# A change to a kernel

A Trainium2 kernel in raw Bass for eight cores. Each change is traced through the code before it is run; then its result is given, and at the end why.

## The inputs

From the reference program:

~~~python
D_MODEL = 1024
BATCH = 4
SEQ = 8192
DEPTH = 1
N_MEM = 256
EPS = 1e-6
MIX_WIDTH = D_MODEL
ATTN_WIDTH = MIX_WIDTH // 2
ATTN_HEAD_DIM = 64
ATTN_Q_HEADS = ATTN_WIDTH // ATTN_HEAD_DIM
ATTN_KV_HEADS = ATTN_Q_HEADS // 4
ATTN_KV_WIDTH = ATTN_KV_HEADS * ATTN_HEAD_DIM
WINDOW = 128
BLOCK = 128
HGRN_WIDTH = MIX_WIDTH - ATTN_WIDTH
HGRN_VAL_DIM = 128
HGRN_HEADS = HGRN_WIDTH // HGRN_VAL_DIM
HGRN_KEY_DIM = 128
HGRN_FDIM = HGRN_HEADS * HGRN_KEY_DIM
CHUNK = 64
IN_SPLITS = (ATTN_WIDTH, ATTN_KV_WIDTH, ATTN_KV_WIDTH, HGRN_FDIM, HGRN_FDIM, HGRN_WIDTH, HGRN_WIDTH)
IN_PROJ_WIDTH = sum(IN_SPLITS)
CA_HEADS = 4
CA_HEAD_DIM = D_MODEL // CA_HEADS
CA_WIDTH = CA_HEADS * CA_HEAD_DIM
D_FF = 2816
CONV_WIDTH = 3
def setup_inputs(seed: int = 0) -> dict:
    key = jax.random.key(seed)
    ks = jax.random.split(key, 24)
    f32 = jnp.float32
    def w(k, shape, fan_in):
        return jax.random.normal(k, shape, f32) * (fan_in ** -0.5)
    def gain(k, shape):
        return 1.0 + 0.01 * jax.random.normal(k, shape, f32)
    return {
        "x": jax.random.normal(ks[0], (BATCH, SEQ, D_MODEL), f32),
        "mem": jax.random.normal(ks[1], (BATCH, N_MEM, D_MODEL), f32),
        "mix_pre_norm": gain(ks[2], (DEPTH, D_MODEL)),
        "w_in": w(ks[3], (DEPTH, D_MODEL, IN_PROJ_WIDTH), D_MODEL),
        "attn_sinks": 0.5 * jax.random.normal(ks[4], (DEPTH, ATTN_Q_HEADS), f32),
        "hgrn_lb_logits": 0.1 * jax.random.normal(ks[5], (DEPTH + 1, HGRN_FDIM), f32),
        "hgrn_out_norm": gain(ks[6], (DEPTH, HGRN_VAL_DIM)),
        "w_out": w(ks[7], (DEPTH, MIX_WIDTH, D_MODEL), MIX_WIDTH),
        "mix_post_norm": gain(ks[8], (DEPTH, D_MODEL)),
        "ca_pre_norm": gain(ks[9], (DEPTH, D_MODEL)),
        "mem_norm": gain(ks[10], (DEPTH, D_MODEL)),
        "ca_wq": w(ks[11], (DEPTH, D_MODEL, CA_WIDTH), D_MODEL),
        "ca_wk": w(ks[12], (DEPTH, D_MODEL, CA_WIDTH), D_MODEL),
        "ca_wv": w(ks[13], (DEPTH, D_MODEL, CA_WIDTH), D_MODEL),
        "ca_wo": w(ks[14], (DEPTH, CA_WIDTH, D_MODEL), CA_WIDTH),
        "ca_post_norm": gain(ks[15], (DEPTH, D_MODEL)),
        "ffn_pre_norm": gain(ks[16], (DEPTH, D_MODEL)),
        "ffn_w_up": w(ks[17], (DEPTH, D_MODEL, 2 * D_FF), D_MODEL),
        "ffn_conv_w": w(ks[18], (DEPTH, CONV_WIDTH, 2 * D_FF), CONV_WIDTH),
        "ffn_conv_b": 0.01 * jax.random.normal(ks[19], (DEPTH, 2 * D_FF), f32),
        "ffn_w_down": w(ks[20], (DEPTH, D_FF, D_MODEL), D_FF),
        "ffn_post_norm": gain(ks[21], (DEPTH, D_MODEL)),
    }
~~~

## The kernel

This version passes the check below. Parts that the changes do not touch are left out, as marked.

~~~python
import numpy as np
from collections import deque
from contextlib import ExitStack
import concourse.bass as bass
import concourse.mybir as mybir
from concourse.bass_utils import run_bass_kernel_spmd
F32 = mybir.dt.float32
BF16 = mybir.dt.bfloat16
AF = mybir.ActivationFunctionType
ALU = mybir.AluOpType
AX = mybir.AxisListType
D = 1024
# ... lines 13 to 18 left out
RING = 8
NCB = 5
NPRE = 31
SIZES = [3, 4, 4, 4, 4, 4, 4, 4]
XBUF = 8
def slot_table():
    names = [f"ck{c}" for c in range(8)] + [f"cv{c}" for c in range(8)]
    names += [f"wq{c}" for c in range(8)] + [f"co{c}" for c in range(8)]
    names += [f"f{h}" for h in range(4)] + [f"i{s}" for s in range(4)] + ["k", "v"]
    names += [f"qh{h}" for h in range(4)] + [f"gh{h}" for h in range(4)] + [f"q{c}" for c in range(4)]
    names += [f"wo{n}{s}" for n in range(2) for s in range(4)]
    names += [f"up{c}" for c in range(2 * NPAIR)]
    names += [f"dn{n}_{s}" for n in range(2) for s in range(11)]
    return {n: i for i, n in enumerate(names)}
# ... lines 33 to 39 stand in the diff
    sub = W[rows][:, n * 512:(n + 1) * 512]
    return sub.reshape(2, 128, 512).transpose(1, 0, 2).reshape(128, 1024)
def build_wslots(inp):
    w_in = np.asarray(inp["w_in"][0], np.float32)
    ws = np.zeros((NSLOT, 128, 1024), np.float32)
    ar = np.arange(128)
    a64 = np.arange(64)
    for c in range(4):
        ws[SLOTS[f"q{c}"]] = _stationary(w_in, np.concatenate([c * 64 + a64, (c + 4) * 64 + a64]))
    ws[SLOTS["k"]] = _stationary(w_in, 512 + ar)
    ws[SLOTS["v"]] = _stationary(w_in, 640 + ar)
    for h in range(4):
        ws[SLOTS[f"qh{h}"]] = _stationary(w_in, 768 + h * 128 + ar)
        ws[SLOTS[f"f{h}"]] = _stationary(w_in, 1280 + h * 128 + ar)
        ws[SLOTS[f"gh{h}"]] = _stationary(w_in, 2304 + h * 128 + ar)
    for s in range(4):
        ws[SLOTS[f"i{s}"]] = _moving(w_in[:, 1792:2304], slice(s * 256, s * 256 + 256), 0)
    w_out = np.asarray(inp["w_out"][0], np.float32)
    rows = np.concatenate([np.concatenate([c * 64 + a64, (c + 4) * 64 + a64]) for c in range(4)] + [512 + np.arange(512)])
    dn = np.asarray(inp["ffn_w_down"][0], np.float32)
    for n in range(2):
        for s in range(4):
            ws[SLOTS[f"wo{n}{s}"]] = _moving(w_out, rows[s * 256:s * 256 + 256], n)
        for s in range(11):
            ws[SLOTS[f"dn{n}_{s}"]] = _moving(dn, slice(s * 256, s * 256 + 256), n)
    cq = np.asarray(inp["ca_wq"][0], np.float32)
    ck = np.asarray(inp["ca_wk"][0], np.float32)
    cv = np.asarray(inp["ca_wv"][0], np.float32)
    co = np.asarray(inp["ca_wo"][0], np.float32)
    for c in range(8):
        ws[SLOTS[f"ck{c}"]] = _stationary(ck, c * 128 + ar)
        ws[SLOTS[f"cv{c}"]] = _stationary(cv, c * 128 + ar)
        ws[SLOTS[f"wq{c}"]] = cq[:, c * 128:(c + 1) * 128].T
        ws[SLOTS[f"co{c}"]] = co[c * 128:(c + 1) * 128]
    up = np.asarray(inp["ffn_w_up"][0], np.float32)
    for c in range(2 * NPAIR):
        ws[SLOTS[f"up{c}"]] = _stationary(up, c * 128 + ar)
    return ws
# ... lines 78 to 114 left out
class Signal:
    def __init__(self, nc, es, name):
        self.sem = es.enter_context(nc.semaphore(name))
        self.n = 0
        self.at = {}
    def up(self, key, by=1):
        self.n += by
        self.at[key] = self.n
        return by
    def due(self, key):
        return self.sem, self.at[key]
class Waits:
# ... lines 127 to 129 left out
    def wait_ge(self, sig, key):
        v = sig.at[key]
        if self.seen.get(id(sig), 0) < v:
            self.seen[id(sig)] = v
            self.e.wait_ge(sig.sem, v)
    def due(self, sig, key):
        self.seen[id(sig)] = max(self.seen.get(id(sig), 0), sig.at[key])
        return sig.due(key)
class Banks:
# ... lines 139 to 144 left out
    def take(self, key, sig, done):
        bank, free = self.free.popleft()
        self.free.append((bank, (sig, done)))
# ... lines 148 to 152 left out
    def then_inc(self, sem, by=1):
        return self
# ... lines 155 to 164 left out
def weave(a, b, lead=1.0):
    ta, tb = sum(c for c, _ in a) or 1, sum(c for c, _ in b) or 1
    out, i, j, pa, pb = [], 0, 0, 0.0, 0.0
    while i < len(a) or j < len(b):
        if j >= len(b) or (i < len(a) and pa / ta <= lead * pb / tb):
            pa += a[i][0]
            out.append(a[i])
            i += 1
        else:
            pb += b[j][0]
            out.append(b[j])
            j += 1
    return out
def front(g, nblk):
# ... lines 179 to 189 left out
    s += [(0, ("PRa", g, 0)), (0, ("PRa", g, 1)), (40 * n, ("IV", g)), (0, ("PRb", g, 0))]
    s += [(8 * n, ("Q", g, c)) for c in range(4)] + [(8 * n, ("K", g)), (0, ("PRb", g, 1))]
    S1, H1, S2, H2, H3, H4 = (lambda b, m=m, c=c: (c, (m, g, b)) for m, c in (
        ("S1", 8), ("H1", 4), ("S2", 9), ("H2", 2), ("H3", 4), ("H4", 1)))
    N2, T2, C2, N3, T3 = (lambda b, m=m, c=c: (c, (m, g, b)) for m, c in (
        ("N2", 0), ("T2", 4), ("C2", 4), ("N3", 0), ("T3", 4)))
    W, C1, C3 = (lambda p, m=m: (16 * min(2, nblk), (m, g, p)) for m in ("W", "C1", "C3"))
    roll = (0, ("ROLL", g))
    if nblk == 1:
        s += [S1(0), H1(0), S2(0), H2(0), roll, H3(0), H4(0), W(0), N2(0), T2(0), C1(0), C2(0), C3(0), N3(0), T3(0)]
        return s
    s += [S1(0), H1(0), S2(0), H2(0), S1(1), H1(1), H3(0), H4(0), S2(1), H2(1), S1(2), H1(2), H3(1), H4(1),
          S2(2), H2(2), W(0), S1(3), H1(3), H3(2), H4(2), N2(0), N2(1), S2(3), H2(3), roll, T2(0), T2(1), H3(3), H4(3),
          C1(0), W(1), C2(0), C2(1), N2(2), N2(3), C3(0), T2(2), T2(3), C1(1), N3(0), C2(2), N3(1), C2(3),
          T3(0), T3(1), C3(1), N3(2), N3(3), T3(2), T3(3)]
    return s
# ... lines 206 to 212 stand in the diff
            s += [(0, ("XL", g + 1, b)) for b in range(NB)]
    for n in range(2):
# ... lines 215 to 221 stand in the diff
        if p:
# ... lines 223 to 228 stand in the diff
            for i in range(m):
                pre.append((4, ("PT", p + 1, i)))
                if i == 0 and m > 3:
                    pre.append((0, ("PN", p + 1, 3)))
    for i in range(SIZES[-1]):
        pre += [(2, ("PK", len(SIZES) - 1, i)), (2, ("PU", len(SIZES) - 1, i))]
    pre.append((0, ("YI",)))
    ca = [(0, ("MN", 0)), (0, ("MN", 1)), (4, ("MT", 0)), (4, ("MT", 1))]
# ... lines 237 to 243 stand in the diff
    for g in range(nmain):
        f = ffn(g, g + 1 >= nmain)
        if g + 1 < nmain:
            k = f.index((16, ("U", g, 4)))
            steps += [(0, ("COR", g))] + f[:k] + weave(front(g + 1, NB), f[k:], 1.08)
        else:
            steps += [(0, ("COR", g))] + f
    return [s for _, s in steps]
def build_program(TH):
    nmain = TH // 512
    nc = bass.Bass("TRN2", target_bir_lowering=False)
    xp = nc.dram_tensor("xp", [NPRE, 128, D], F32, kind="ExternalInput").ap()
    xm = nc.dram_tensor("xm", [1 + 4 * nmain, 128, D], F32, kind="ExternalInput").ap()
    mem = nc.dram_tensor("mem", [2, 128, D], F32, kind="ExternalInput").ap()
    ws = nc.dram_tensor("wslots", [NSLOT, 128, 1024], F32, kind="ExternalInput").ap()
    vecs_d = nc.dram_tensor("vecs", [128, NVEC], F32, kind="ExternalInput").ap()
    gains_d = nc.dram_tensor("gains", [6, 128, D], F32, kind="ExternalInput").ap()
# ... lines 261 to 263 left out
    wb = nc.dram_tensor("wb", [NSLOT + 16, 128, 1024], BF16, kind="Internal").ap()
    es = ExitStack()
    def sb(shape, dt, name):
        return es.enter_context(nc.sbuf_tensor("t_" + name, list(shape), dt))
    X = [sb([128, D], F32, f"X{i}") for i in range(XBUF)]
# ... lines 269 to 290 left out
    ring = [sb([128, 1024], BF16, f"ring{i}") for i in range(RING)]
# ... lines 292 to 318 left out
    MIXPRE, FFNPRE, MIXPOST, CAPOST, FFNPOST = gain
# ... lines 320 to 325 left out
    pw = aT[:].rearrange("p j n -> p (j n)")[:, 0:10240].rearrange("p (s n) -> p s n", n=1024)
    PW = {"f": 0, "i": 4, "k": 8, "v": 9}
    KmT = qT[:].rearrange("p a n -> p (a n)").rearrange("p (c m) -> p c m", m=256)
    kp = [kt, qs]
    vt = [vtok, gs]
    front_banks = Banks([es.enter_context(nc.psum_tensor(f"fbank{i}", [128, 512], F32)) for i in range(3)])
    ffn_all = [es.enter_context(nc.psum_tensor(f"ubank{i}", [128, 512], F32)) for i in range(4)]
    ffn_banks = Banks(ffn_all[:3])
    UB = ffn_all[3]
    tbank = Banks([es.enter_context(nc.psum_tensor("tbank", [128, 1024], BF16))])
    anybank = ffn_all[0]
    tany = tbank.first[0]
# ... lines 338 to 360 stand in the diff
    def xid(g, b):
        return NPRE + (0 if g < 0 else 1 + 4 * g + b)
    def pid(p, b):
        return sum(SIZES[:p]) + b
    def pair(g, p):
        return [0] if g < 0 else [2 * p, 2 * p + 1]
    def numbered():
        n = 0
        for s in steps:
            keys = {"PN": 1, "MN": 1, "N1": 1, "N2": 1, "N3": 1}.get(s[0], 0)
            if keys:
                order[s] = n
                n += 1
            elif s[0] == "C1":
# ... lines 375 to 380 left out
    TURN = {"PN": "PT", "MN": "MT", "N1": "T1", "N2": "T2", "N3": "T3", "P": "C2"}
# ... lines 382 to 387 left out
    for s in steps:
        if s[0] == "U":
            npairs[s[1], s[2]] = len(npairs)
    pair_of = {i: s for s, i in npairs.items()}
    gelu_of = {}
    for g in range(nmain):
        done = 0
        for s in steps:
            if s[0] == "G" and s[1] == g:
                for j in range(done, s[2] + 1):
                    gelu_of[g, j] = s[2]
                done = s[2] + 1
# ... lines 400 to 405 stand in the diff
        def weights(name):
# ... lines 407 to 418 stand in the diff
                if i == 0 and free:
                    m._wait_ge(*free)
            m.then_inc(mm.sem, mm.up(key))
        def turn(key, src, n, ready, sig, done):
            t, free = tbank.take(key, sig, done)
            W.wait_ge(*ready)
            for k in range(n):
                m = e.transpose(t[:, k * 128:(k + 1) * 128], src(k), ident[:])
                if k == 0 and free:
                    m._wait_ge(*free)
            m.then_inc(mm.sem, mm.up(key))
# ... lines 430 to 437 left out
        def pn(*a):
            pass
        def pt(p, b):
            turn_tile(("PT", p, b), ("PN", p, b))
        def pkv():
            W.wait_ge(dve, ("PT", 0, 0))
            b, free = front_banks.take(("PK0",), act, ("PK0",))
            W.wait_ge(pwin, "pw")
            group(b[:, 0:128], [(pw[:, PW["k"], k * 128:(k + 1) * 128], hT[:, k, 0:128]) for k in range(8)], ("PK0",), free)
            b, free = front_banks.take(("PV0",), dve, ("PV0",))
# ... lines 448 to 453 stand in the diff
        def pi(p, b):
            o, free = front_banks.take(("PI", p, b), act, ("PI", p, b))
            group(o[:], [(hT[:, k, b * 128:(b + 1) * 128], pw[:, PW["i"] + k // 2, (k % 2) * 512:(k % 2 + 1) * 512])
                         for k in range(8)], ("PI", p, b), free)
        def pk(p, b):
            turn(("PK", p, b), lambda h: kp[p % 2][:, h, b * 128:(b + 1) * 128], 4, (dve, ("kp", p, 3)), act, ("PK", p, b))
        def pu(p, b):
            W.wait_ge(act, ("PK", p, b))
            W.wait_ge(act, ("PI", p, b))
            for h in range(4):
                m = e.matmul(UB[:, h * 128:(h + 1) * 128], ktok[b % 2][:, h * 128:(h + 1) * 128],
                             vt[p % 2][:, b, h * 128:(h + 1) * 128], start=p == 0 and b == 0 and h == 0,
                             stop=p == len(SIZES) - 1 and b == SIZES[p] - 1 and h == 3, skip_group_check=True)
            m.then_inc(mm.sem, mm.up(("PU", p, b)))
# ... lines 468 to 471 left out
        def ck(c, m="CK", name="ck"):
# ... lines 473 to 477 left out
        def cv(c):
            ck(c, "CV", "cv")
        def af(h):
            ww = [weights(f"wq{2 * h + d}") for d in range(2)]
# ... lines 482 to 511 left out
        def iv(g):
# ... lines 513 to 521 left out
            used(*[j for _, j in ii], jv)
# ... lines 523 to 526 left out
        def s1(g, b):
# ... lines 528 to 530 left out
            for i, mk in enumerate((mp, mask[0])):
                pb = []
                for v in range(2):
                    o, free = front_banks.take(("S1", g, b, i, v), act, ("S1", g, b, i, v))
                    pb.append(o)
# ... lines 536 to 574 left out
        def h2(g, b):
            W.wait_ge(act, ("H1", g, b))
            W.wait_ge(act, (g, "i", b))
            o, free = front_banks.take(("U", g, b), dve, ("Y", g, b))
# ... lines 579 to 583 left out
            m.then_inc(mm.sem, mm.up(("U", g, b)))
# ... lines 585 to 615 left out
        def w(g, p):
# ... lines 617 to 619 left out
            rows(g, "W", p, lambda n, s: f"wo{n}{s}",
# ... lines 621 to 623 left out
        def c1(g, p):
            W.wait_ge(dve, ("T2", g, pair(g, p)[-1]))
            rows(g, "C1", p, lambda n, s: f"A{n}{s}", lambda b, c: hTc[b % 2][:, c, :], act)
        def c2(g, b):
            turn_tile(("C2", g, b), ("P", g, b))
        def c3(g, p):
            W.wait_ge(dve, ("C2", g, pair(g, p)[-1]))
            rows(g, "C3", p, lambda n, s: f"B{n}{s}", lambda b, c: hTc[b % 2][:, c, :], dve)
        def t3(g, b):
            turn_tile(("T3", g, b), ("N3", g, b))
        def uh_(j):
            ww = [weights(f"up{c}") for c in (j, NPAIR + j)]
            W.wait_ge(dve, ("T3", -1, 0))
            o, free = ffn_banks.take(("UH", j), act, ("UH", j))
            for i, (w_, _) in enumerate(ww):
# ... lines 639 to 645 left out
        def u(g, j):
            W.wait_ge(dve, ("T3", g, NB - 1))
            for c in (j, NPAIR + j):
                w_, jw = weights(f"up{c}")
                o, free = ffn_banks.take(("U", g, "ffn", c), dve, ("tap2", g, c))
                group(o[:], [(w_[:, k_ * 128:(k_ + 1) * 128], hTf[:, k_, :]) for k_ in range(8)], ("U", g, "ffn", c), free)
                used(jw)
        def d(g, n, s):
            if s == 0:
                at["d"] = [ffn_banks.take(("D", g, n, b), dve, ("DE", g, n, b)) for b in range(NB)]
            w_, j = weights(f"dn{n}_{s}")
            for i in range(2):
                W.wait_ge(pool, ("aT", g, 2 * s + i))
                for b, (o, free) in enumerate(at["d"]):
# ... lines 660 to 668 left out
        W.wait_ge(masks_in, "masks")
        W.wait_ge(dve, "ones")
        W.wait_ge(act, "esink")
        does = {"PT": pt, "PKV": pkv, "PF": pf, "PI": pi, "PK": pk, "PU": pu, "YI": yi, "MT": mt, "CK": ck, "CV": cv,
                "AF": af, "BF": bf, "T1": t1_, "F": f, "QH": qh, "GH": gh, "IV": iv, "Q": q, "K": k, "S1": s1, "S2": s2,
                "H1": h1, "H2": h2, "H3": h3, "H4": h4, "W": w, "T2": t2, "C1": c1, "C2": c2, "C3": c3, "T3": t3,
                "UH": uh_, "U": u, "D": d}
        for i, s in enumerate(steps):
            at["step"] = i
            if s[0] in does:
                does[s[0]](*s[1:])
    def scalar(e):
        W = Waits(e)
# ... lines 682 to 692 left out
        def square(bank, key, accum):
# ... lines 694 to 696 left out
            squares.append(("ss", *key))
# ... lines 698 to 701 left out
        def fb(key):
            return front_banks.of.get(key, anybank)
        def ub(key):
            return ffn_banks.of.get(key, anybank)
        def pn(p, b):
            i = pid(p, b)
            W.wait_ge(xin[i % XBUF], i)
            norm(("PN", p, b), X[i % XBUF][:])
        def pkv():
            from_bank(kT[:, 0:128], fb(("PK0",))[:, 0:128], AF.Copy, ("PK0",), ("PK0",))
        def pf(p, h):
            N = SIZES[p] * 128
# ... lines 714 to 716 left out
        def pi(p, b):
            if p > 1 and b < SIZES[p - 2]:
                W.wait_ge(mm, ("PU", p - 2, b))
            from_bank(vt[p % 2][:, b, :], fb(("PI", p, b))[:], AF.Copy, ("PI", p, b), ("PI", p, b))
        def pk(p, b):
# ... lines 722 to 724 left out
            elif p:
                W.wait_ge(mm, ("PU", p - 1, SIZES[p - 1] - 1))
            from_bank(ktok[b % 2][:], tany[:, 0:512], AF.Copy, ("PK", p, b), ("PK", p, b))
        def mn(i):
            W.wait_ge(memin, "mem")
            norm(("MN", i), tpost[:, i, :])
        def ck(c):
# ... lines 732 to 741 left out
        def bf(h):
            for n in range(2):
                for mh in range(2):
                    W.wait_ge(folded, "A1")
                    from_bank(stage[:, 4 * n + h, mh * 512:(mh + 1) * 512], ub(("BF", h, n, mh))[:], AF.Copy,
                              ("BF", h, n, mh), ("BF", h, n, mh))
        def n1(g, b):
            i = xid(g, b)
            W.wait_ge(xin[i % XBUF], i)
            norm(("N1", g, b), X[i % XBUF][:])
        def f(g, h):
            if g < 0:
                W.wait_ge(dve, ("kp", len(SIZES) - 1, 3))
# ... lines 755 to 758 left out
        def qh(g, h):
            N = nblk(g) * 128
            if g < 0:
                W.wait_ge(mm, ("PK", len(SIZES) - 1, SIZES[-1] - 1))
# ... lines 763 to 765 left out
        def gh(g, h):
            N = nblk(g) * 128
            if g < 0:
                W.wait_ge(mm, ("PU", len(SIZES) - 1, SIZES[-1] - 1))
# ... lines 770 to 778 left out
        def iv(g):
            for b in range(nblk(g)):
                if g < 0:
                    W.wait_ge(mm, ("PU", len(SIZES) - 1, SIZES[-1] - 1))
# ... lines 783 to 785 left out
        def prb(g, hp):
# ... lines 787 to 789 left out
            if g >= 0:
                W.wait_ge(dve, ("X", g - 1, "C3", nblk(g - 1) - 1))
# ... lines 792 to 801 left out
        def k(g):
            N = nblk(g) * 128
            if g >= 0:
                W.wait_ge(pool, ("ROLL", g - 1))
# ... lines 806 to 821 left out
        def h1(g, b):
            if b > 1:
                W.wait_ge(mm, ("U", g, b - 2))
# ... lines 825 to 842 left out
        def post(g, tag, p):
            o = 8 if tag == "C3" else 0
# ... lines 845 to 856 left out
        def n2(g, b):
            W.wait_ge(dve, ("X", g, "W", b))
            norm(("N2", g, b), X[xid(g, b) % XBUF][:])
        def c1(g, p):
            if p or g >= 0:
                W.wait_ge(dve, ("P", g, pair(g, p - 1)[-1]) if p else ("P", g - 1, nblk(g - 1) - 1))
            for n in range(2):
                for b in pair(g, p):
                    for i in range(2):
                        hh = 2 * n + i
                        e.activation(out=P[:, b % 2, hh * 256:(hh + 1) * 256], in_=fb(("C1", g, b, n))[:, i * 256:(i + 1) * 256],
                                     func=AF.Exp, scale=1.0 / 16.0, bias=nmx[:, b % 2, hh:hh + 1],
                                     accum_out=den[:, b % 2, hh:hh + 1])._wait_ge(*W.due(dve, ("nmx", g, b, n))).then_inc(
                                         act.sem, act.up(("C1", g, b, n)))
        def c3(g, p):
            post(g, "C3", p)
        def n3(g, b):
            W.wait_ge(dve, ("X", g, "C3", b))
            norm(("N3", g, b), X[xid(g, b) % XBUF][:])
        def uh_(j):
# ... lines 877 to 883 stand in the diff
            if i >= NCB:
                W.wait_ge(pool, ("aT", *pair_of[i - NCB]))
            if j == 0:
                W.wait_ge(pool, ("COR", g))
            for a, c in enumerate((j, NPAIR + j)):
                key = ("U", g, "ffn", c)
                from_bank(cbuf[:, i % NCB, a, :], ub(key)[:], AF.Identity, key, ("c0", g, c),
                          bias=vecs[:, V_CB + c:V_CB + c + 1], scale=vecs[:, V_CW + 88 + c:V_CW + 88 + c + 1])
                from_bank(uh[:, c, :], ub(key)[:, 510:512], AF.Copy, key, ("u", g, c))
        def gelu(g, k_):
            for j in batch[g, k_]:
                c = cbuf[:, npairs[g, j] % NCB, 0, :]
                e.activation(out=c, in_=c, func=AF.Gelu_apprx_tanh)._wait_ge(*W.due(pool, ("cor", g, j))).then_inc(
                    act.sem, act.up(("gelu", g, j)))
        def de(g, n):
            for b in range(NB):
                square(ub(("D", g, n, b))[:], ("D", g, n, b), fs[:, n, b:b + 1])
        def fp(g):
            e.activation(out=fs[:, 3, :], in_=fs[:, 2, :], func=AF.Ln, bias=EPS, scale=1.0 / D)._wait_ge(
                *W.due(dve, ("sum", "D", g))).then_inc(act.sem, act.up(("ln", "D", g)))
            e.activation(out=fs[:, 4, :], in_=fs[:, 3, :], func=AF.Exp, scale=-0.5)._wait_ge(
                *W.due(act, ("ln", "D", g))).then_inc(act.sem, act.up(("rs", "D", g)))
        W.wait_ge(cin, "rest")
        e.activation(out=esink[:], in_=cbuf[0:2, 0, 0, :], func=AF.Exp).then_inc(act.sem, act.up("esink"))
        e.activation(out=lbt, in_=lbt, func=AF.Exp)._wait_ge(*W.due(dve, "lbt")).then_inc(act.sem, act.up("lb1"))
        e.activation(out=lbt, in_=lbt, func=AF.Ln, bias=1.0, scale=1.0)._wait_ge(*W.due(act, "lb1")).then_inc(
            act.sem, act.up("lb2"))
        e.activation(out=lbt, in_=lbt, func=AF.Exp, scale=-1.0)._wait_ge(*W.due(act, "lb2")).then_inc(act.sem, act.up("lb3"))
# ... lines 912 to 918 stand in the diff
    def vector(e):
        W = Waits(e)
        def fb(key):
            return front_banks.of.get(key, anybank)
        def ub(key):
            return ffn_banks.of.get(key, anybank)
        def from_bank(o, bank, key, done):
            e.tensor_copy(o, bank)._wait_ge(*W.due(mm, key)).then_inc(dve.sem, dve.up(done))
        def norm(key, x, gain_):
            c = order[key] % 32
            t = hr[order[key] % 3]
            before = tile_before(key)
            if before:
                W.wait_ge(mm, before)
            if gain_ is None:
                e.tensor_scalar(t[:], x, st[:, 2, c:c + 1], None, ALU.mult)._wait_ge(*W.due(act, key)).then_inc(
                    dve.sem, dve.up(key))
            else:
                e.scalar_tensor_tensor(t[:], x, st[:, 2, c:c + 1], gain_[:], ALU.mult, ALU.mult)._wait_ge(
                    *W.due(act, key)).then_inc(dve.sem, dve.up(key))
# ... lines 939 to 944 stand in the diff
                W.wait_ge(mm, ("PI", p - 1, SIZES[p - 1] - 1))
            turned_to(hT[:, :, b * 128:(b + 1) * 128], ("PT", p, b))
        def pkv():
            from_bank(Vw[:, 0, :], fb(("PV0",))[:, 0:128], ("PV0",), ("PV0",))
        def pf(p, h):
            N = SIZES[p] * 128
            if p == 0:
                e.memset(bb[:, h, 0:1], 1.0).then_inc(dve.sem, dve.up(("W0", p, h)))
            else:
                M = SIZES[p - 1] * 128
                e.tensor_copy(bb[:, h, 0:1], bb[:, h, M:M + 1])._wait_ge(*W.due(dve, ("kp", p - 1, h))).then_inc(
# ... lines 956 to 961 left out
            if p > 1:
                W.wait_ge(mm, ("PK", p - 2, SIZES[p - 2] - 1))
            e.scalar_tensor_tensor(kp[p % 2][:, h, :N], th[:, h, :N], -1.0, bb[:, h, 0:N], ALU.add, ALU.mult)._wait_ge(
                *W.due(dve, ("scan", p, h))).then_inc(dve.sem, dve.up(("kp", p, h)))
        def yi():
            W.wait_ge(mm, ("PU", len(SIZES) - 1, SIZES[-1] - 1))
            e.tensor_copy(Y[:], UB[:].rearrange("p (h v) -> p h v", v=128)).then_inc(dve.sem, dve.up(("YI",)))
        def mn(i):
            W.wait_ge(memgain, "mem")
# ... lines 971 to 973 left out
        def n1(g, b):
            norm(("N1", g, b), X[xid(g, b) % XBUF][:], MIXPRE)
        def t1_(g, b):
            if g < 0:
                W.wait_ge(mm, ("PI", len(SIZES) - 1, SIZES[-1] - 1))
# ... lines 979 to 996 left out
        def iv(g):
            for b in range(nblk(g)):
                if g >= 0:
                    W.wait_ge(pool, ("ROLL", g - 1))
                from_bank(Vw[:, b + 1, :], fb((g, "v", b))[:, 0:128], (g, "v", b), (g, "v", b))
        def prb(g, hp):
# ... lines 1003 to 1036 left out
        def h2(g, b):
# ... lines 1038 to 1048 left out
            e.tensor_tensor(Y[:], fb(("U", g, b))[:].rearrange("p (h v) -> p h v", v=128), z3, ALU.add)._wait_ge(
                *W.due(mm, ("U", g, b))).then_inc(dve.sem, dve.up(("Y", g, b)))
# ... lines 1051 to 1057 left out
        def post(g, tag, p, gain_):
            o = 8 if tag == "C3" else 0
# ... lines 1060 to 1069 left out
            for b in pair(g, p):
                x = X[xid(g, b) % XBUF]
# ... lines 1072 to 1076 left out
        def n2(g, b):
            norm(("N2", g, b), X[xid(g, b) % XBUF][:], None)
        def t2(g, b):
            if g >= 0 and b < 2:
                W.wait_ge(mm, ("C3", g - 1, nblk(g - 1) - 1, 1))
            elif b > 1:
                W.wait_ge(mm, ("C3", g, b - 2, 1))
            turned_to(hTc[b % 2][:], ("T2", g, b))
        def c1(g, p):
            for n in range(2):
                for b in pair(g, p):
                    key = ("C1", g, b, n)
# ... lines 1089 to 1093 left out
            for b in pair(g, p):
# ... lines 1095 to 1099 left out
                e.reciprocal(rd[:, b % 2, :], den[:, b % 2, :])._wait_ge(*W.due(act, ("C1", g, b, 1))).then_inc(
# ... lines 1101 to 1104 left out
        def c2(g, b):
            W.wait_ge(mm, ("C1", g, b, 1))
            turned_to(hTc[b % 2][:], ("C2", g, b))
        def c3(g, p):
            post(g, "C3", p, CAPOST)
        def n3(g, b):
            norm(("N3", g, b), X[xid(g, b) % XBUF][:], FFNPRE)
        def t3_(g, b):
            if g < 0:
                W.wait_ge(mm, ("BF", 3, 1, 1))
            elif g == 0:
                W.wait_ge(mm, ("UH", NPAIR - 1))
# ... lines 1117 to 1123 stand in the diff
                cc = cbuf[:, i % NCB, a, :]
                e.scalar_tensor_tensor(cc[:, 1:512], o[:, 0:511], vecs[:, V_CW + 44 + c:V_CW + 44 + c + 1], cc[:, 1:512],
                                       ALU.mult, ALU.add)._wait_ge(*W.due(act, ("u", g, c))).then_inc(
                                           dve.sem, dve.up(("tap1", g, c)))
                e.scalar_tensor_tensor(cc[:, 2:512], o[:, 0:510], vecs[:, V_CW + c:V_CW + c + 1], cc[:, 2:512],
                                       ALU.mult, ALU.add)._wait_ge(*W.due(dve, ("tap1", g, c))).then_inc(
                                           dve.sem, dve.up(("tap2", g, c)))
        def de(g, n):
            h = slice(n * 512, (n + 1) * 512)
            W.wait_ge(pool, ("aT", g, NPAIR - 1))
            for b in range(NB):
                e.tensor_tensor(tD[:, b, n, :], ub(("D", g, n, b))[:], FFNPOST[:, h], ALU.mult)._wait_ge(
                    *W.due(act, ("ss", "D", g, n, b))).then_inc(dve.sem, dve.up(("DE", g, n, b)))
        def fp(g):
            e.tensor_tensor(fs[:, 2, :], fs[:, 0, :], fs[:, 1, :], ALU.add).then_inc(dve.sem, dve.up(("sum", "D", g)))
            W.wait_ge(dve, ("DE", g, 1, NB - 1))
            for b in range(NB):
                x = X[xid(g, b) % XBUF]
# ... lines 1142 to 1145 left out
        e.memset(rmask[:], 1.0).then_inc(dve.sem, dve.up("ones"))
        e.memset(rmask[:].rearrange("p (c t) -> p c t", t=128)[:, :, 0:1], 0.0)._wait_ge(*W.due(dve, "ones")).then_inc(
            dve.sem, dve.up("ones"))
        e.memset(dK[:, :, 0:1], 1.0).then_inc(dve.sem, dve.up("ones"))
        W.wait_ge(cin, "rest")
        e.tensor_tensor(lbt, vecs[:, V_LB + 4:V_LB + 8], vecs[:, V_LB:V_LB + 4], ALU.subtract).then_inc(
            dve.sem, dve.up("lbt"))
        W.wait_ge(act, "lb3")
        e.tensor_scalar(lbA, lbt, 0.5, 0.5, ALU.mult, ALU.add).then_inc(dve.sem, dve.up("lb"))
        e.tensor_scalar(lbB, lbt, -0.5, 0.5, ALU.mult, ALU.add).then_inc(dve.sem, dve.up("lb"))
        e.tensor_scalar(nB, lbB, -float(128 ** -0.5), None, ALU.mult)._wait_ge(*W.due(dve, "lb")).then_inc(
# ... lines 1157 to 1163 stand in the diff
    def gpsimd(e):
        W = Waits(e)
        def roll(g):
            n = nblk(g)
            W.wait_ge(mm, ("S2", g, n - 1))
            e.tensor_copy(kT[:, 0:128], kT[:, n * 128:(n + 1) * 128]).then_inc(pool.sem, pool.up(("rollk", g)))
            e.tensor_copy(Vw[:, 0, :], Vw[:, n, :]).then_inc(pool.sem, pool.up(("ROLL", g)))
        def prb(g, hp):
            if hp == 0:
                if g >= 0:
                    W.wait_ge(dve, ("gv", g - 1, 1))
                    e.tensor_copy(dK[:, :, 0:1], dK[:, :, nblk(g - 1):nblk(g - 1) + 1]).then_inc(
                        pool.sem, pool.up(("dK0", g)))
                else:
                    pool.at["dK0", g] = pool.n
        def corr(g):
            W.wait_ge(act, ("u", g - 1, 2 * NPAIR - 1) if g else ("UH", NPAIR - 1))
            if g:
                W.wait_ge(pool, ("cor", g - 1, NPAIR - 1))
            w0 = vecs[:, V_CW:V_CW + 44]
            w1 = vecs[:, V_CW + 44:V_CW + 88]
            e.tensor_tensor(cot[:, :, 0], uh[:, :, 0], w0, ALU.mult).then_inc(pool.sem, pool.up(("cot", g)))
            e.tensor_tensor(cot[:, :, 1], uh[:, :, 1], w1, ALU.mult).then_inc(pool.sem, pool.up(("cot", g)))
# ... lines 1187 to 1193 stand in the diff
                cc = cbuf[:, i % NCB, a, 0:2]
                e.tensor_tensor(cc, cc, cor[:, c, :], ALU.add)._wait_ge(*W.due(dve, ("tap2", g, c))).then_inc(
                    pool.sem, pool.up(("cor", g, j)))
        def gelu(g, k_):
            if g:
                W.wait_ge(mm, ("D", g - 1, 1, NB - 1))
            else:
                W.wait_ge(mm, ("PI", len(SIZES) - 1, SIZES[-1] - 1))
            for j in batch[g, k_]:
                i = npairs[g, j] % NCB
                e.tensor_tensor(aT[:, j, :], cbuf[:, i, 0, :], cbuf[:, i, 1, :], ALU.mult)._wait_ge(
                    *W.due(act, ("gelu", g, j))).then_inc(pool.sem, pool.up(("aT", g, j)))
        def fp(g):
            for b in range(NB):
                i = xid(g, b)
                W.wait_ge(dve, ("X", g, "D", b))
                e.dma_start(out=out[4 * g + b], in_=X[i % XBUF][:]).then_inc(xout[i % XBUF].sem, xout[i % XBUF].up(i, 16))
        e.dma_start(out=ident[:], in_=cst_d[0]).then_inc(masks_in.sem, masks_in.up("masks", 16))
        for i in range(4):
# ... lines 1213 to 1242 stand in the diff
            e.dma_start(out=X[i % XBUF][:], in_=src).then_inc(xin[i % XBUF].sem, xin[i % XBUF].up(i, 16))
        def pn(p, b):
            i = pid(p, b) + XBUF
            if i <= NPRE + NB:
                load(i, xp[i] if i < NPRE else xm[i - NPRE], dve, ("PN", p, b))
        def xl(g, b):
            i = xid(g, b)
            if g > 1:
                load(i, xm[i - NPRE], xout[i % XBUF], i - XBUF)
            elif i - XBUF < NPRE:
                load(i, xm[i - NPRE], dve, ("PN", len(SIZES) - 1, i - XBUF - sum(SIZES[:-1])))
            else:
                load(i, xm[i - NPRE], dve, ("N3", -1, 0))
        def stored(name, n, key):
            W.wait_ge(act, key)
            i = FOLD[f"{name}{n}0"]
            e.dma_start(out=wb[i:i + 4].rearrange("s p n -> p s n"), in_=stage[:, 4 * n:4 * n + 4, :]).then_inc(
                folded.sem, folded.up(f"{name}{n}", 16))
        def af(h):
            if h % 2:
                stored("A", h // 2, ("AF", h, 3))
        def bf(h):
            if h == 3:
                stored("B", 0, ("BF", h, 0, 1))
                stored("B", 1, ("BF", h, 1, 1))
# ... lines 1268 to 1275 stand in the diff
        e.dma_start(out=FFNPOST[:], in_=gains_d[5]).then_inc(memgain.sem, memgain.up("mem", 16))
# ... lines 1277 to 1286 stand in the diff
            e.wait_ge(o.sem, o.n if o.n else 1)
    for program in (tensor, scalar, vector, gpsimd, sync):
        program(Count())
    for s in signals:
        s.n = 0
        s.at = dict(s.at)
    for b in (front_banks, ffn_banks, tbank):
        b.restart()
    block = es.enter_context(nc.Block())
    block.tensor(tensor)
    block.scalar(scalar)
# ... lines 1298 to 1300 left out
    es.close()
    return nc
def run_cores(inputs, trace=False):
    x = np.asarray(inputs["x"], np.float32)
    mem = np.asarray(inputs["mem"], np.float32)
    B, T, _ = x.shape
    TH = T // 2
    ws = build_wslots(inputs)
# ... lines 1309 to 1312 left out
    for c in range(2 * B):
# ... lines 1314 to 1318 left out
        xp = np.ascontiguousarray(xs[:128 * NPRE][::-1]).reshape(NPRE, 128, D)
        xm = np.ascontiguousarray(xs[128 * NPRE:]).reshape(-1, 128, D)
        cst, sk = build_cst(half, sinks)
        in_maps.append({"xp": xp, "xm": xm, "mem": np.ascontiguousarray(mem[b]).reshape(2, 128, D), "wslots": ws,
# ... lines 1323 to 1329 left out
def kernel(**inputs):
    out, _ = run_cores(inputs)
    return out
~~~

## The check

Each version is built for the chip and then run in the instruction-level simulator with its race detector on. The run must end, and the outputs must be finite and agree with the reference within bounds. A version can fail by a data race, a semaphore race, a deadlock, NaN or inf, wrong values, a read of memory that it has not written, or a refusal by the build. The simulator fills memory that was never written with NaN and refuses most reads of bytes that still belong to an earlier tile. The race detector takes semaphore waits and drains, with what follows from them, as order. Queue order serves between TensorE's matmuls and transposes, except in the row-tile case below; on another engine it does not order a compute instruction's write after an earlier compute instruction's read, whatever the distance. It also counts as data races, when nothing orders them, two engines on one PSUM bank and 32-partition quadrant, reads included; two matmuls from different row tiles of one tiling mode into one bank and quadrant; and two Pool instructions in which different Q7 cores both read or both write the same 16 partitions, the cores being counted from each operand's start partition. A wait on an engine's compute instruction covers its earlier compute instructions. Most reads of SBUF or PSUM bytes last written under another tensor's name are refused, padding included.

## Change 1, to the kernel above

~~~diff
--- before.py
+++ after.py
@@ -33,7 +33,8 @@
 SLOTS = slot_table()
 NSLOT = len(SLOTS)
 FOLD = {f"{m}{n}{s}": NSLOT + i for i, (m, n, s) in enumerate((m, n, s) for m in "AB" for n in range(2) for s in range(4))}
-CAST = [("ck", 0, 16), ("wq", 16, 32), ("in", 32, 54), ("wo", 54, 62), ("up0", 62, 84), ("up1", 84, 106), ("dn", 106, 128)]
+ONCE = SLOTS["f0"]
+CAST = range(SLOTS["f0"], SLOTS["up0"], 2)
 def _stationary(W, cols):
     return W[:, cols].reshape(8, 128, 128).transpose(1, 0, 2).reshape(128, 1024)
 def _moving(W, rows, n):
@@ -206,7 +207,7 @@
 def ffn(g, last):
     s = []
     for j in range(NPAIR):
-        s.append((16, ("U", g, j)))
+        s += [(16, ("U", g, j)), (0, ("V", g, j))]
         if j % 3 == 2 or j == NPAIR - 1:
             s.append((0, ("G", g, j)))
         if j == 2 and g and not last:
@@ -215,7 +216,7 @@
         s += [(8, ("D", g, n, q)) for q in range(11)] + [(0, ("DE", g, n))]
     return s + [(0, ("FP", g))]
 def plan(nmain):
-    pre = [(0, ("PN", 0, b)) for b in range(SIZES[0])] + [(4, ("PT", 0, b)) for b in range(SIZES[0])] + [(3, ("PKV",))]
+    pre = [(0, ("PN", 0, b)) for b in range(SIZES[0])] + [(4, ("PT", 0, b)) for b in range(SIZES[0])]
     for p, n in enumerate(SIZES):
         a = [(2 * n, ("PF", p, h)) for h in range(4)] + [(8, ("PI", p, b)) for b in range(n)]
         b = []
@@ -223,6 +224,8 @@
             for i in range(SIZES[p - 1]):
                 b += [(2, ("PK", p - 1, i)), (2, ("PU", p - 1, i))]
         pre += weave(b, a, 1.1)
+        if p == 0:
+            pre.append((3, ("PKV",)))
         if p + 1 < len(SIZES):
             m = SIZES[p + 1]
             pre += [(0, ("PN", p + 1, i)) for i in range(3)]
@@ -237,7 +240,8 @@
     ca += [(4, ("CK", c)) for c in range(8)] + [(4, ("CV", c)) for c in range(8)]
     ca += [(8, ("AF", h)) for h in range(4)] + [(8, ("BF", h)) for h in range(4)]
     k = next(i for i, (_, s) in enumerate(pre) if s == ("PF", 1, 0))
-    steps = pre[:k] + weave(ca, pre[k:], 1.15)
+    cast = [(1, ("CAST", i)) for i in CAST]
+    steps = pre[:k] + weave(cast, weave(ca, pre[k:], 1.15), 1.1)
     steps += front(-1, 1)
     steps += [(0, ("XL", 1, b)) for b in range(NB)]
     steps += weave([(16, ("UH", j)) for j in range(NPAIR)], front(0, NB), 1.1)
@@ -338,23 +342,28 @@
     cin = Signal(nc, es, "constants_in")
     masks_in = Signal(nc, es, "masks_in")
     memin = Signal(nc, es, "mem_in")
+    pregain = Signal(nc, es, "mix_pre_gain_in")
     memgain = Signal(nc, es, "mem_gain_in")
     postgain = Signal(nc, es, "ffn_post_gain_in")
-    pwin = Signal(nc, es, "prefix_weights_in")
-    cast = {n: Signal(nc, es, f"cast_{n}") for n, _, _ in CAST}
+    pwf = Signal(nc, es, "prefix_gate_weights_in")
+    pwin = Signal(nc, es, "prefix_other_weights_in")
+    cast = Signal(nc, es, "mixer_weights_cast")
     folded = Signal(nc, es, "folded_stored")
     win = [Signal(nc, es, f"weights_in{i}") for i in range(RING)]
+    back = [Signal(nc, es, f"weights_kept{i}") for i in range(RING)]
     xin = [Signal(nc, es, f"x_in{i}") for i in range(XBUF)]
     xout = [Signal(nc, es, f"x_out{i}") for i in range(XBUF)]
     mm = Signal(nc, es, "matmuls_done")
     act = Signal(nc, es, "scalar_wrote")
     dve = Signal(nc, es, "vector_wrote")
     pool = Signal(nc, es, "gpsimd_wrote")
-    signals = [cin, masks_in, memin, memgain, postgain, pwin, *cast.values(), folded, *win, *xin, *xout, mm, act, dve, pool]
+    signals = [cin, masks_in, memin, pregain, memgain, postgain, pwf, pwin, cast, folded, *win, *back, *xin, *xout, mm, act, dve, pool]
     for s in signals:
         s.at = Table()
     steps = plan(nmain)
     stream = []
+    first_use = {}
+    last_use = {}
     order = {}
     def nblk(g):
         return 1 if g < 0 else NB
@@ -400,6 +409,25 @@
     batch = {}
     for (g, j), k in gelu_of.items():
         batch.setdefault((g, k), []).append(j)
+    def cast_on_the_way(j):
+        name = stream[j]
+        if name in FOLD:
+            return False
+        i = SLOTS[name]
+        return i < ONCE or (i >= SLOTS["up0"] and name not in stream[:j])
+    def kept(j):
+        return cast_on_the_way(j) and SLOTS[stream[j]] >= ONCE
+    def fetches(mine):
+        at = {}
+        for j in range(len(stream)):
+            if cast_on_the_way(j) == mine:
+                at.setdefault(last_use[j - RING] + 1 if j >= RING else 0, []).append(j)
+        return at
+    def slot_free(W, j):
+        if j >= RING:
+            W.wait_ge(mm, ("w", j - RING))
+            if kept(j - RING):
+                W.wait_ge(back[j % RING], j - RING)
     def tensor(e):
         W = Waits(e)
         at = {"w": 0}
@@ -407,12 +435,14 @@
             j = at["w"]
             at["w"] += 1
             if len(stream) <= j:
-                stream.append((at["step"], name))
+                stream.append(name)
+                first_use[j] = at["step"]
             W.wait_ge(win[j % RING], j)
             return ring[j % RING], j
         def used(*js):
             for j in js:
                 mm.at["w", j] = mm.n
+                last_use[j] = at["step"]
         def group(o, pairs, key, free):
             for i, (l, r) in enumerate(pairs):
                 m = e.matmul(o, l, r, start=i == 0, stop=i == len(pairs) - 1)
@@ -448,6 +478,7 @@
             group(b[:, 0:128], [(hT[:, k, 0:128], pw[:, PW["v"], k * 128:(k + 1) * 128]) for k in range(8)], ("PV0",), free)
         def pf(p, h):
             N = SIZES[p] * 128
+            W.wait_ge(pwf, "f")
             W.wait_ge(dve, ("PT", p, SIZES[p] - 1))
             b, free = front_banks.take(("PF", p, h), act, ("PF", p, h))
             group(b[:, :N], [(pw[:, PW["f"] + h, k * 128:(k + 1) * 128], hT[:, k, :N]) for k in range(8)], ("PF", p, h), free)
@@ -877,7 +908,7 @@
             for i, c in enumerate((j, NPAIR + j)):
                 from_bank(uh[:, c, :], ub(("UH", j))[:, 2 * i:2 * i + 2], AF.Copy, ("UH", j), ("UH", j) if i else ("UH", j, 0),
                           scale=vecs[:, V_HF:V_HF + 1])
-        def u(g, j):
+        def v_(g, j):
             i = npairs[g, j]
             if j < NCB and g:
                 W.wait_ge(dve, ("X", g - 1, "D", NB - 1))
@@ -912,7 +943,7 @@
         does = {"PN": pn, "PKV": pkv, "PF": pf, "PI": pi, "PK": pk, "MN": mn, "CK": ck, "CV": cv, "AF": af, "BF": bf,
                 "N1": n1, "F": f, "QH": qh, "GH": gh, "PRa": pra, "IV": iv, "PRb": prb, "K": k, "S1": s1, "S2": s2,
                 "H1": h1, "H2": h2, "H3": h3, "H4": h4, "W": w, "N2": n2, "C1": c1, "C3": c3, "N3": n3, "UH": uh_,
-                "U": u, "G": gelu, "DE": de, "FP": fp}
+                "V": v_, "G": gelu, "DE": de, "FP": fp}
         for s in steps:
             if s[0] in does:
                 does[s[0]](*s[1:])
@@ -939,6 +970,7 @@
         def turned_to(o, key):
             from_bank(o, tany[:].rearrange("p (k t) -> p k t", t=128), key, key)
         def pn(p, b):
+            W.wait_ge(pregain, "in")
             norm(("PN", p, b), X[pid(p, b) % XBUF][:], MIXPRE)
         def pt(p, b):
             if p:
@@ -1117,7 +1149,7 @@
             else:
                 W.wait_ge(mm, ("U", g - 1, "ffn", 2 * NPAIR - 1))
             turned_to(hTf[:, :, b * 128:(b + 1) * 128], ("T3", g, b))
-        def u(g, j):
+        def v_(g, j):
             i = npairs[g, j]
             for a, c in enumerate((j, NPAIR + j)):
                 o = ub(("U", g, "ffn", c))
@@ -1157,7 +1189,7 @@
             dve.sem, dve.up("lb"))
         does = {"PN": pn, "PT": pt, "PKV": pkv, "PF": pf, "YI": yi, "MN": mn, "MT": mt, "N1": n1, "T1": t1_, "PRa": pra,
                 "IV": iv, "PRb": prb, "Q": q, "S2": s2, "H1": h1, "H2": h2, "H4": h4, "W": w, "N2": n2, "T2": t2,
-                "C1": c1, "C2": c2, "C3": c3, "N3": n3, "T3": t3_, "U": u, "DE": de, "FP": fp}
+                "C1": c1, "C2": c2, "C3": c3, "N3": n3, "T3": t3_, "V": v_, "DE": de, "FP": fp}
         for s in steps:
             if s[0] in does:
                 does[s[0]](*s[1:])
@@ -1187,7 +1219,7 @@
             e.tensor_tensor(cor[:, :, 1], uh[:, :, 1], w0, ALU.mult).then_inc(pool.sem, pool.up(("cot", g)))
             e.tensor_tensor(cor[:, :, 0], cot[:, :, 0], cot[:, :, 1], ALU.add)._wait_ge(*W.due(pool, ("cot", g))).then_inc(
                 pool.sem, pool.up(("COR", g)))
-        def u(g, j):
+        def v_(g, j):
             i = npairs[g, j]
             W.wait_ge(pool, ("COR", g))
             for a, c in enumerate((j, NPAIR + j)):
@@ -1213,30 +1245,43 @@
             e.dma_start(out=mask[i][:], in_=cst_d[1 + i]).then_inc(masks_in.sem, masks_in.up("masks", 16))
         e.dma_start(out=sel[:], in_=cst_d[6, 0:2, :]).then_inc(masks_in.sem, masks_in.up("masks", 16))
         s0 = SLOTS["f0"]
-        for a in range(0, 10, 2):
+        for a in (0, 2):
+            e.dma_start(out=pw[:, a:a + 2, :], in_=ws[s0 + a:s0 + a + 2].rearrange("s p n -> p s n")).then_inc(
+                pwf.sem, pwf.up("f", 16))
+        for a in (4, 6, 8):
             e.dma_start(out=pw[:, a:a + 2, :], in_=ws[s0 + a:s0 + a + 2].rearrange("s p n -> p s n")).then_inc(
                 pwin.sem, pwin.up("pw", 16))
-        for n, a, b in CAST:
-            for i in range(a, b, 2):
-                e.dma_start(out=wb[i:i + 2], in_=ws[i:i + 2]).then_inc(cast[n].sem, cast[n].up("all", 16))
-        does = {"ROLL": roll, "PRb": prb, "COR": corr, "U": u, "G": gelu, "FP": fp}
-        for s in steps:
+        def cast_(i):
+            e.dma_start(out=wb[i:i + 2], in_=ws[i:i + 2]).then_inc(cast.sem, cast.up("all", 16))
+        mine = fetches(True)
+        does = {"ROLL": roll, "PRb": prb, "COR": corr, "V": v_, "G": gelu, "FP": fp, "CAST": cast_}
+        for i, s in enumerate(steps):
+            for j in mine.get(i, []):
+                slot_free(W, j)
+                e.dma_start(out=ring[j % RING][:], in_=ws[SLOTS[stream[j]]]).then_inc(
+                    win[j % RING].sem, win[j % RING].up(j, 16))
             if s[0] in does:
                 does[s[0]](*s[1:])
     def sync(e):
         W = Waits(e)
-        at = {"w": 0}
         def fetch(j):
-            name = stream[j][1]
-            if j >= RING:
-                W.wait_ge(mm, ("w", j - RING))
+            name = stream[j]
+            slot_free(W, j)
             if name in FOLD:
                 W.wait_ge(folded, name[:2])
                 i = FOLD[name]
             else:
                 i = SLOTS[name]
-                W.wait_ge(next(cast[n] for n, a, b in CAST if a <= i < b), "all")
+                if i < SLOTS["up0"]:
+                    W.wait_ge(cast, "all")
+                else:
+                    k = stream.index(name)
+                    W.wait_ge(back[k % RING], k)
             e.dma_start(out=ring[j % RING][:], in_=wb[i]).then_inc(win[j % RING].sem, win[j % RING].up(j, 16))
+        def keep(j):
+            W.wait_ge(win[j % RING], j)
+            e.dma_start(out=wb[SLOTS[stream[j]]], in_=ring[j % RING][:]).then_inc(
+                back[j % RING].sem, back[j % RING].up(j, 16))
         def load(i, src, sig, key):
             if key:
                 W.wait_ge(sig, key)
@@ -1268,8 +1313,10 @@
                 e.dma_start(out=FFNPOST[:], in_=gains_d[4]).then_inc(postgain.sem, postgain.up("in", 16))
         e.dma_start(out=vecs[:], in_=vecs_d).then_inc(cin.sem, cin.up("rest", 16))
         e.dma_start(out=cbuf[0:2, 0, 0, :], in_=sink_d).then_inc(cin.sem, cin.up("rest", 16))
-        e.dma_start(out=MIXPRE[:], in_=gains_d[0]).then_inc(cin.sem, cin.up("rest", 16))
-        for i in range(XBUF):
+        for i in range(3):
+            load(i, xp[i], None, None)
+        e.dma_start(out=MIXPRE[:], in_=gains_d[0]).then_inc(pregain.sem, pregain.up("in", 16))
+        for i in range(3, XBUF):
             load(i, xp[i], None, None)
         for i in (1, 2, 3):
             e.dma_start(out=gain[i][:], in_=gains_d[i]).then_inc(memgain.sem, memgain.up("mem", 16))
@@ -1277,10 +1324,16 @@
         e.dma_start(out=cmask[:], in_=cst_d[5]).then_inc(memgain.sem, memgain.up("mem", 16))
         e.dma_start(out=tpost[:, :, :], in_=mem.rearrange("b p n -> p b n")).then_inc(memin.sem, memin.up("mem", 16))
         does = {"PN": pn, "XL": xl, "AF": af, "BF": bf}
+        mine = fetches(False)
+        keeps = {}
+        for j in first_use:
+            if kept(j):
+                keeps.setdefault(first_use[j], []).append(j)
         for i, s in enumerate(steps):
-            while at["w"] < len(stream) and stream[at["w"]][0] == i:
-                fetch(at["w"])
-                at["w"] += 1
+            for j in mine.get(i, []):
+                fetch(j)
+            for j in keeps.get(i, []):
+                keep(j)
             if s[0] in does:
                 does[s[0]](*s[1:])
         for o in xout:
~~~

### Trace

1. Hunks in diff order.
 - `CAST` becomes `range(f0, up0, 2)`, with `ONCE = SLOTS["f0"]`.
 - `ffn` adds a step ("V", g, j) after each U.
 - `plan` moves ("PKV",) from before the p = 0 loop body to after its PF and PI steps. It also weaves CAST steps in.
 - New signals `pregain`, `pwf`, `back`; `cast` becomes one semaphore; new tables `first_use`, `last_use`.
 - New helpers `cast_on_the_way`, `kept`, `fetches`, `slot_free`.
 - `weights` and `used` record steps.
 - Tensor `pf` gains `W.wait_ge(pwf, "f")`.
 - `u` is renamed `v_` on scalar, vector and gpsimd.
 - Vector `pn` waits for `pregain`.
 - gpsimd splits the `pw` loads between `pwf` and `pwin`, issues CAST on the way, and fetches some ring slots straight from `ws`.
 - sync fetches the rest, and `keep` writes ring slots back to `wb`.
 - MIXPRE moves behind three X loads.

2. Slot numbers: ck 0-7, cv 8-15, wq 16-23, co 24-31, f 32-35, i 36-39, k 40, v 41, qh 42-45, gh 46-49, q 50-53, wo 54-61, up 62-105, dn 106-127. CAST runs 32, 34, ..., 60, which is 15 DMAs and 240 counts. `wb[i:i+2]` for i = 60 ends at slot 61, so f to wo are all covered. Consumers wait only for the full 240, so the shared semaphore cannot be met by a partial set. Slots 0-31 are never read from `wb`: `cast_on_the_way` sends them to gpsimd each time. This closes. A casting DMA must be issued from GpSimd per the Trainium skill's page on DMA, and `ws` F32 into BF16 `ring` is issued there.

3. V split. Tensor still has "U" in its table; the three other engines have "V" at the position just after U. No engine keeps an old "U" handler apart from tensor. `f.index((16, ("U", g, 4)))` in `plan` still finds a tuple. With zero cost, V sits after U in the list, and weave keeps the order within each list. Closed.

4. MIXPRE. Vector `pn` now waits for `pregain`, whose single DMA gives 16. Later uses in `n1` come after PN on the same queue with the wait seen. Closed.

5. PKV moved: does a later write to `hT` overtake its reads? `pkv` reads `hT[:, k, 0:128]`. Vector `pt(1, 0)` waits for `("PI", 0, 2)`, which now precedes PKV. However, `turned_to` also waits on `mm` for ("PT", 1, 0), whose transposes tensor issues after PKV, so that wait covers the PKV matmuls. Closed by `from_bank`'s `_wait_ge(*W.due(mm, key))`.

6. PKV moved: which waits went with it? The old order on tensor was PT, PKV, PF, PI, and `pkv` holds `W.wait_ge(pwin, "pw")`, then counting all five `pw` loads. The new order for p = 0, with `b` empty, is PF(0,0..3), PI(0,0..2), then PKV.
 - PF reads `pw[:, PW["f"] + h, ...]`, entries 0-3. These are loaded by `for a in (0, 2)` on `pwf`, two DMAs, 32 counts, and `pf` waits for "f". Closed for PF.
 - PI reads `pw[:, PW["i"] + k // 2, ...]`, entries 4-7. These are loaded by `for a in (4, 6, 8)` on `pwin`, three DMAs, 48 counts.
 Does anything make PI wait for `pwin`? Tensor `pi` is printed whole: `front_banks.take(...)`, then `group(o[:], ...)`. `group` waits only for `free`. PF's waits are `pwf` and vector's ("PT", 0, 2). The printed preamble waits are `masks`, "ones" and "esink"; the lines before them are left out. The waits in `pkv` follow PI.

7. Could the `pwf` wait imply the later loads? The Trainium skill's page on DMA says that DMAs are not ordered with each other and that only the full semaphore count shows that data has landed. The `pwf` DMAs are also issued before the `pwin` ones, so their arrival says nothing of entries 4-7. Could vector or scalar carry the order? X comes through `xin` and MIXPRE through `pregain`, both from sync DMAs; neither touches `pwin`. So the matmuls of PI(0, 0) read `pw` entries 4-7 with nothing ordering them after the DMA writes. If the three loads, 3 MiB of F32 source on the same 16 engines, are slow, the bytes would even be unwritten. The pair is unordered whatever the timing.

8. Ring signals. `win[r]` is now raised by both gpsimd and sync. `Signal.up` sets `self.at[key] = self.n` in the order in which the programs are traced, `(tensor, scalar, vector, gpsimd, sync)`. Gpsimd therefore numbers all of its fetches first: 32 for ck to co if each is used once, then 44 up, then 22 dn, about 12 per ring slot, 192 counts. Sync's fetches are numbered after those. A front(-1) weight such as `wo00`, fetched by sync, gets a value near 208 on its slot, while on the chip only about four earlier gpsimd loads (64 counts) plus its own 16 have arrived. Tensor's `W.wait_ge(win[j % RING], j)` would then stand below its target, and the later up fetch into that slot waits for `mm ("w", j)`. That is a stuck cycle, unless the left-out `Table` changes the numbering, which nothing printed suggests. It is met only at the first mixer weight in front(-1), after the whole prefix.

9. `keep(j)` waits for `win` at j, reads the ring, and raises `back`; `slot_free` waits for both the matmul and `back` before reuse. `stream.index(name)` finds the kept first use. The data order is sound apart from the numbering in step 8.

10. Weighing. Two faults stand. The unordered read of `pw` entries 4-7 by PI(0, b) is met among the first matmuls and holds on every schedule for a detector that goes by waits. The mixed numbering of `win` comes much later in the run. An uninitialised read is a timing-dependent face of the first. The forecast is a data race on `pw` between the gpsimd DMA and the first PI matmuls.

Verdict before the run: it fails with a data race (chance of passing: 3 in 100).

### Result

The version failed with a data race.

~~~text
RaceCondition: Single-core race (core 0)
READ(t_aT) without proper synchronization with prior op WRITE(t_aT) that updates prefix_other_weights_in to 16, but this READ only waited on prefix_other_weights_in >= 0. The prior op is SDMA packets on SWDGE queue 0 (qPoolDynamic) engines 0,1,2,3,4,5,6,7,8,9,10,11,12,13,14,15 (#8 on engine 0).
Prior Instruction I-18603 :  PL DMACopy out=[dt.bfloat16@t_aT_set+4096:[[11264, 128], [1024, 2], [1, 1024]]] in=[dt.float32@wslots_set+4718592:[[1024, 128], [131072, 2], [1, 1024]]] queue=qPoolDynamic mode=Copy oob_is_err=True cce_op=AluOpType.bypass single_packet=False ant_dge_precooked=False  update:S[prefix_other_weights_in]+=16
Current Instruction I-110 :  PE Matmult wait:S[scalar_wrote]>=15 out=[dt.float32@fbank1_set:[[512, 128], [1, 512]]] in=[dt.bfloat16@t_aT_set+4096:[[11264, 128], [1, 512]], dt.bfloat16@t_hT_set:[[4096, 128], [1, 128]]] start_tensor_calc=True stop_tensor_calc=False tile_size=(128, 128) tile_position=(0, 0) 
~~~

## Trying a fix

Steps 6 and 7 found it: `t_aT` offset 4096 is `pw` entry 4, I-110 the first matmul of PI(0, 0), and `prefix_other_weights_in` is `pwin`, which `pi` must await before reading. The patch also mends the `win` numbering of step 8, where counts must follow j.

~~~diff
--- before.py
+++ after.py
@@ -424,4 +424,9 @@
                 at.setdefault(last_use[j - RING] + 1 if j >= RING else 0, []).append(j)
         return at
+    def filled(j):
+        s = win[j % RING]
+        by = s.up(j, 16)
+        s.at[j] = 16 * (j // RING + 1)
+        return by
     def slot_free(W, j):
         if j >= RING:
@@ -484,4 +489,5 @@
             group(b[:, :N], [(pw[:, PW["f"] + h, k * 128:(k + 1) * 128], hT[:, k, :N]) for k in range(8)], ("PF", p, h), free)
         def pi(p, b):
+            W.wait_ge(pwin, "pw")
             o, free = front_banks.take(("PI", p, b), act, ("PI", p, b))
             group(o[:], [(hT[:, k, b * 128:(b + 1) * 128], pw[:, PW["i"] + k // 2, (k % 2) * 512:(k % 2 + 1) * 512])
@@ -1260,5 +1266,5 @@
                 slot_free(W, j)
                 e.dma_start(out=ring[j % RING][:], in_=ws[SLOTS[stream[j]]]).then_inc(
-                    win[j % RING].sem, win[j % RING].up(j, 16))
+                    win[j % RING].sem, filled(j))
             if s[0] in does:
                 does[s[0]](*s[1:])
@@ -1278,5 +1284,5 @@
                     k = stream.index(name)
                     W.wait_ge(back[k % RING], k)
-            e.dma_start(out=ring[j % RING][:], in_=wb[i]).then_inc(win[j % RING].sem, win[j % RING].up(j, 16))
+            e.dma_start(out=ring[j % RING][:], in_=wb[i]).then_inc(win[j % RING].sem, filled(j))
         def keep(j):
             W.wait_ge(win[j % RING], j)
~~~

The wait for 48 on `pwin` covers all three loads before any PI. Each ring slot is filled once per eight stream entries, and `slot_free` orders each fill after the previous one's matmuls and write-back, so 16 * (j // RING + 1) is the count on either queue. Every new wait points to an earlier or the same step, so no cycle is seen. The left-out `rows`, `Table` and tile bookkeeping remain the risk, since nothing after the prefix has yet run. Chance of passing: 77 in 100.

The patched version stopped with an error in the simulator.

~~~text
RuntimeError: Attempt to update semaphore #110 weights_in0 but it's being used by a software dma
~~~

### A second try, on top of the first

The `pw` race is no longer what the run reports; a second fault of change 1 shows, and the first try's cure for step 8 fell short. The message names semaphore #110, `weights_in0`, which is `win[0]`. Change 1 lets two queues raise it: gpsimd for slots fetched from `ws` and sync for slots fetched from `wb`. A gpsimd DMA is a software DMA, and the simulator refuses another queue's update to a semaphore that such a DMA uses. Renumbering in `filled` corrected the counts but kept the shared semaphore. The repair has to give each queue its own semaphore per ring slot, with tensor and `keep` waiting on the one that fills j. Each is then numbered in its own queue's order, so the renumbering in `filled` goes. No other printed signal is raised by DMAs of both queues.

~~~diff
--- before.py
+++ after.py
@@ -351,4 +351,5 @@
     folded = Signal(nc, es, "folded_stored")
     win = [Signal(nc, es, f"weights_in{i}") for i in range(RING)]
+    wcast = [Signal(nc, es, f"weights_cast_in{i}") for i in range(RING)]
     back = [Signal(nc, es, f"weights_kept{i}") for i in range(RING)]
     xin = [Signal(nc, es, f"x_in{i}") for i in range(XBUF)]
@@ -358,5 +359,5 @@
     dve = Signal(nc, es, "vector_wrote")
     pool = Signal(nc, es, "gpsimd_wrote")
-    signals = [cin, masks_in, memin, pregain, memgain, postgain, pwf, pwin, cast, folded, *win, *back, *xin, *xout, mm, act, dve, pool]
+    signals = [cin, masks_in, memin, pregain, memgain, postgain, pwf, pwin, cast, folded, *win, *wcast, *back, *xin, *xout, mm, act, dve, pool]
     for s in signals:
         s.at = Table()
@@ -425,8 +426,5 @@
         return at
     def filled(j):
-        s = win[j % RING]
-        by = s.up(j, 16)
-        s.at[j] = 16 * (j // RING + 1)
-        return by
+        return (wcast if cast_on_the_way(j) else win)[j % RING]
     def slot_free(W, j):
         if j >= RING:
@@ -443,5 +441,5 @@
                 stream.append(name)
                 first_use[j] = at["step"]
-            W.wait_ge(win[j % RING], j)
+            W.wait_ge(filled(j), j)
             return ring[j % RING], j
         def used(*js):
@@ -1266,5 +1264,5 @@
                 slot_free(W, j)
                 e.dma_start(out=ring[j % RING][:], in_=ws[SLOTS[stream[j]]]).then_inc(
-                    win[j % RING].sem, filled(j))
+                    filled(j).sem, filled(j).up(j, 16))
             if s[0] in does:
                 does[s[0]](*s[1:])
@@ -1284,7 +1282,7 @@
                     k = stream.index(name)
                     W.wait_ge(back[k % RING], k)
-            e.dma_start(out=ring[j % RING][:], in_=wb[i]).then_inc(win[j % RING].sem, filled(j))
+            e.dma_start(out=ring[j % RING][:], in_=wb[i]).then_inc(filled(j).sem, filled(j).up(j, 16))
         def keep(j):
-            W.wait_ge(win[j % RING], j)
+            W.wait_ge(filled(j), j)
             e.dma_start(out=wb[SLOTS[stream[j]]], in_=ring[j % RING][:]).then_inc(
                 back[j % RING].sem, back[j % RING].up(j, 16))
~~~

Each DMA semaphore now has one issuing queue, and its counts rise in that queue's own order of j, so every wait target equals what has been issued. Slot reuse still goes through `slot_free`, so a later fill on either semaphore follows the earlier readers. The cost is eight more semaphores, under the 256 on the core, of which some are reserved, with #110 in the middle of the list. Left-out `rows` and the untested part after the prefix could still hide another fault. Chance of passing: 80 in 100.

The patched version passed the check.

The run confirms the wait in `pi` and the separate `win` and `wcast` semaphores; it was not made on a chip. The patch cures both faults and keeps the moved PKV and the fetches from both queues. PI again waits for all three `pwin` loads, also entries 8 and 9, which only PKV reads. No run tested `filled` alone. The forecast's "#110 in the middle of the list" is false: ten signals are created before it, 43 after.

## Why change 1 failed

The deciding rule for `pw` is the Trainium skill's, on its DMA page: only the full semaphore count shows that data has landed. Before the change, PKV stood ahead of the p = 0 PF and PI steps, and its wait on the tensor engine covered every later reader of `pw`. With PKV moved behind them, PI(0, b) had no wait on `pwin` before it. A chip could therefore multiply by bytes not yet loaded; the damage depends on timing.

The second fault has its own rule, which the simulator's refusal states: a semaphore that a software DMA is using takes no update from elsewhere. Before the change each ring slot was filled by sync alone, from `wb`, so each `win` had one issuing queue and rose in stream order. The change gave some fills to gpsimd, whose DMAs are software DMAs, and left both queues on one signal. It also broke the counts: the programs are traced with gpsimd before sync, so a shared signal numbers all of gpsimd's fills first, whatever the order on the chip. One signal per queue and slot mends both.

The trace in hindsight. The forecast was right. Step 6 decided it, and step 7 rightly refused to let `pwf` stand in for `pwin`.

Step 8 saw rightly that gpsimd and sync share `win`, and expected a stuck cycle from the numbering. That hang never ran: the race came first, and with the counts corrected the simulator still refused the shared semaphore, which step 8 did not foresee. The patched version, with one semaphore per queue and slot, ended its run. Step 8's "value near 208" for `wo00` is too low: `("IV", g)`, the Q steps and K fetch, by their slot names, ten weights into eight ring slots before W, so 208 fits a slot's first sync fetch only. Its count of what has arrived there, four gpsimd loads and the fetch's own 16, leaves out the same earlier sync fetches. It also leaned on the unprinted `Table`.

To carry over. When a step that holds a DMA wait is moved later on its engine, or its semaphore is split, list each reader that now precedes it and check that a wait before each, its own or one that it follows, still covers the load of the very bytes it reads. When gpsimd DMAs take over some of the loads that another queue's DMAs signal, give them their own semaphore.
